# A change to a kernel

A Trainium2 kernel in Tile. Each change is traced through the code before it is run; then its result is given, and at the end why.

## The inputs

From the reference program:

~~~python
D_MODEL = 1024
BATCH = 1
SEQ = 1024
DEPTH = 1
N_MIXERS = 2
N_A_LAYERS = (DEPTH + N_MIXERS - 1) // N_MIXERS
N_B_LAYERS = DEPTH // N_MIXERS
A_HEADS = D_MODEL // 128
A_HEAD_DIM = 128
A_V_DIM = 128
Q_RANK = 256
KV_RANK = 256
IDX_HEADS = 8
IDX_DIM = 64
TOPK_MAX = 256
Q_BLOCK = 128
A_IN = Q_RANK + KV_RANK + IDX_DIM + IDX_HEADS
NUM_BUCKETS = 32
MAX_DISTANCE = 128
G_HEADS = 4
G_KD = D_MODEL // 2
G_VD = D_MODEL
G_DK = G_KD // G_HEADS
G_DV = G_VD // G_HEADS
G_RANK = 16
GATE_TAU = 16.0
CHUNK = 64
B_IN = 2 * G_KD + 2 * G_VD + G_RANK
D_FF = 2816
CONV_WIDTH = 3
EPS = 1e-6
kernel_name = "hybrid_dsa_gla_convffn"
_drawn_inputs = setup_inputs
def setup_inputs(seed: int = 0) -> dict:
    key = jax.random.key(seed)
    ks = iter(jax.random.split(key, 40))
    f32 = jnp.float32
    def w(shape, fan_in):
        return jax.random.normal(next(ks), shape, f32) * fan_in ** -0.5
    def gain(shape):
        return 1.0 + 0.05 * jax.random.normal(next(ks), shape, f32)
    def small(shape, s=0.02):
        return s * jax.random.normal(next(ks), shape, f32)
    nA, nB = N_A_LAYERS, N_B_LAYERS
    return {
        "x": jax.random.normal(next(ks), (BATCH, SEQ, D_MODEL), f32),
        "c": jax.random.normal(next(ks), (BATCH, D_MODEL), f32),
        "rel_bias": small((NUM_BUCKETS, A_HEADS), 0.2),
        "a_w_in": w((nA, D_MODEL, A_IN), D_MODEL),
        "a_g_cq": gain((nA, Q_RANK)),
        "a_g_ckv": gain((nA, KV_RANK)),
        "a_w_uq": w((nA, Q_RANK, A_HEADS * A_HEAD_DIM), Q_RANK),
        "a_w_uk": w((nA, A_HEADS, A_HEAD_DIM, KV_RANK), A_HEAD_DIM),
        "a_w_uv": w((nA, A_HEADS, KV_RANK, A_V_DIM), KV_RANK),
        "a_w_qi": w((nA, Q_RANK, IDX_HEADS * IDX_DIM), Q_RANK),
        "a_w_o": w((nA, A_HEADS * A_V_DIM, D_MODEL), A_HEADS * A_V_DIM),
        "b_w_in": w((nB, D_MODEL, B_IN), D_MODEL),
        "b_w_g2": w((nB, G_RANK, G_KD), G_RANK),
        "b_b_g": small((nB, G_KD)),
        "b_g_norm": gain((nB, G_VD)),
        "b_w_o": w((nB, G_VD, D_MODEL), G_VD),
        "ada_w": w((DEPTH, D_MODEL, 6 * D_MODEL), D_MODEL),
        "ada_b": small((DEPTH, 6 * D_MODEL)),
        "g_mix": gain((DEPTH, D_MODEL)),
        "g_ffn": gain((DEPTH, D_MODEL)),
        "f_w_in": w((DEPTH, D_MODEL, 2 * D_FF), D_MODEL),
        "f_conv_w": w((DEPTH, CONV_WIDTH, D_FF), CONV_WIDTH),
        "f_conv_b": small((DEPTH, D_FF)),
        "f_w_out": w((DEPTH, D_FF, D_MODEL), D_FF),
        "g_final": gain((D_MODEL,)),
    }
def setup_inputs(seed=0):
    import zlib
    import numpy as np
    out = dict(_drawn_inputs(seed))
    spreads = {}
    factors = {'rel_bias': 4.442, 'a_g_cq': 4.461, 'a_g_ckv': 3.092, 'g_mix': 3.35, 'f_conv_b': 6.658}
    for name, (base, spread) in spreads.items():
        noise = np.random.default_rng([zlib.crc32(name.encode()), seed]).standard_normal(out[name].shape)
        drawn = base * np.exp(spread * noise) if base else spread * noise
        out[name] = __import__('jax').numpy.asarray(drawn.astype(out[name].dtype))
    for name, factor in factors.items():
        out[name] = (out[name] * factor).astype(out[name].dtype)
    return out
~~~

## The kernel

This version passes the check below. Parts that the changes do not touch are left out, as marked.

~~~python
import heapq
import math
from contextlib import ExitStack
import numpy as np
import concourse.bass as bass
import concourse.tile as tile
from concourse import mybir
F = mybir.dt.float32
R = mybir.dt.float32r
U = mybir.dt.uint32
BF = mybir.dt.bfloat16
AF = mybir.ActivationFunctionType
OP = mybir.AluOpType
T, D, P = 1024, 1024, 128
NT, KD = T // P, D // P
H, HD, RANK = 8, 128, 256
IH, ID = 8, 64
A_IN = 584
NSEL = 256
DFF = 2816
NF = DFF // P
EPS = 1e-6
MASKED = -1.0e30
NEAR = 2 * P
NSLOT = 35
PASSES = 5
FILL_A = 4
FILL_1 = (3, 8, 13, 18, 23, 28)
FILL_2 = (0, 2, 4, 6, 8, 10)
SPLIT = 6
LAGS = ((0, 0), (1, 2), (2, 3), (3, 4))
STEPS_D = (0, 2, 4, 6, 8, 10, 12, 14, 16, 18)
STEEP = 2.0 ** 26
TOPK_STEPS = 26
ADA_AT, ADA_STEP = 10, 0.9
ON_ACT = (5, 7)
WO_AT = (24, 32, 38, 41, 44, 46, 48, 49)
I32 = mybir.dt.int32
LATER = (1.5, 3.0, 1.5)
LEAD = 2
D_LAG = 3
APART = 5
END_DVE = {(1, 0), (1, 1), (3, 0), (3, 1), (5, 0), (5, 1), (7, 1)}
END_LATER = (0.6, 1.9, 0.9, 1.4)
LOAD_AT = (3, 3)
FO_AT = (2, 4, 7)
def body(ctx, tc, a):
    nc = tc.nc
    pe, act, dve, pool = nc.tensor, nc.scalar, nc.vector, nc.gpsimd
    const = ctx.enter_context(tc.tile_pool(name="const", bufs=1))
    big_pool = ctx.enter_context(tc.tile_pool(name="big", bufs=2))
    slots = ctx.enter_context(tc.tile_pool(name="slots", bufs=NSLOT))
    dram = ctx.enter_context(tc.tile_pool(name="dram", bufs=1, space=bass.MemoryType.DRAM))
    ctx.enter_context(tc.manual_schedule())
    psum_ctx = ctx.enter_context(ExitStack())
    psum = psum_ctx.enter_context(tc.tile_pool(name="psum", bufs=4, space=bass.MemoryType.PSUM))
    def big(shape, dt, name):
        return big_pool.tile(shape, dt, name=name, tag="big")
    def slot(shape, dt, name):
        return slots.tile(shape, dt, name=name, tag="slot")
    def bank2(name):
        return psum.tile([P, 1024], F, name=name, tag="ps")
    def col(n, name, dt=F):
        return const.tile([P, n], dt, name=name)
    def cyc(n, name, bufs, dt=F):
        return const.tile([P, n], dt, name=name, tag=name, bufs=bufs)
    def split(dst_h, dst_l, src, low):
        act.copy(dst_h, src)
        low.tensor_tensor(dst_l, src, dst_h.bitcast(F), op=OP.subtract)
    def three(out, lh, ll, rh, rl, first, last):
        pe.matmul(out, lh, rh, start=first, stop=False)
        pe.matmul(out, lh, rl, start=False, stop=False)
        pe.matmul(out, ll, rh, start=False, stop=last)
    def pipelined(units, order):
        depth = max(lag for _, lag in order)
        for r in range(len(units) + depth):
            for s, lag in order:
                if 0 <= r - lag < len(units):
                    units[r - lag][s]()
    small = const.tile([P, 8 + 48 + 16 + 4 + 22 * 4 + 6 + 8], F, name="small")
    nc.sync.dma_start(small, a["small"])
    c_t = small[:, 0:8]
    adab = small[:, 8:56]
    gmix = small[:, 56:64]
    gffn = small[:, 64:72]
    gcq = small[:, 72:74]
    gckv = small[:, 74:76]
    convw = small[:, 76:142]
    convb = small[:, 142:164]
    zval = small[:, 164:170]
    iota8 = small[:, 170:178]
    ident = const.tile([P, P], F, name="ident")
    nc.sync.dma_start(ident, a["ident"])
    misc, misc_end = slot([P, 1024], F, "misc"), [0]
    def mis(n, dt=F):
        o = misc_end[0]
        misc_end[0] = o + n
        v = misc[:, o:o + n]
        return v if dt == F else v.bitcast(dt)
    tri = mis(P)
    ones = const.tile([P, P], F, name="ones")
    pool.memset(ones, 1.0)
    mhalf = col(1, "mhalf")
    pool.memset(mhalf, -0.5)
    cond = col(8, "cond")
    act.activation(cond, c_t, AF.Silu)
    def ada_load(m, k):
        w = slot([P, 1024], F, f"ada{m}_{k}")
        nc.sync.dma_start(w, a["ada_w"][k * P:(k + 1) * P, m * D:(m + 1) * D])
        return w
    def ada_step(acc, w, k):
        if k == 0:
            dve.tensor_scalar(acc, w, cond[:, 0:1], None, op0=OP.mult)
        else:
            dve.scalar_tensor_tensor(acc, w, cond[:, k:k + 1], acc, op0=OP.mult, op1=OP.add)
    def ada_cols(acc, m, name):
        ps = bank2("adac")
        for k in range(KD):
            pe.matmul(ps[:, k:k + 1], acc[:, k * P:(k + 1) * P], ones[:, 0:1], start=True, stop=True)
        out = col(8, name)
        dve.tensor_tensor(out, ps[:, 0:8], adab[:, m * 8:(m + 1) * 8], op=OP.add)
        return out
    def ada_row(acc, m, name):
        row = slot([P, 1024], F, name)
        nc.sync.dma_start(row, bass.AP(tensor=a["ada_b"].tensor, offset=a["ada_b"].offset + m * D,
                                       ap=[[0, P], [1, D]]))
        ps = bank2("adar")
        for j in range(2):
            pe.matmul(ps[:, j * 512:(j + 1) * 512], ones, acc[:, j * 512:(j + 1) * 512], start=True, stop=True)
        dve.tensor_tensor(row, ps, row, op=OP.add)
        return row
    def ada_all(m):
        acc = slot([P, 1024], F, f"acc{m}")
        for k in range(KD):
            ada_step(acc, ada_load(m, k), k)
        return acc
    ada = {}
    def ada_piece(m, k):
        if k == 0:
            ada[m] = slot([P, 1024], F, f"acc{m}")
        ada_step(ada[m], ada_load(m, k), k)
    def rstd(ss, n, width, name):
        t = cyc(width, name, 4)
        dve.tensor_scalar(t, ss, 1.0 / n, EPS, op0=OP.mult, op1=OP.add)
        r = cyc(width, name + "r", 4)
        pool.tensor_tensor(r, t, mhalf.to_broadcast([P, width]), op=OP.pow)
        return r
    def bc(cols):
        return cols[:, :, None].to_broadcast([P, cols.shape[-1], P])
    def norm(src):
        ss = cyc(1, "ss", 4)
        xn = slot([P, 1024], F, "xn")
        act.activation(xn, src, AF.Square, accum_out=ss)
        rs = rstd(ss, D, 1, "rx")
        dve.tensor_scalar(xn, src, rs, None, op0=OP.mult)
        return xn
    def modulate_t(xn, amul, shift, out_h, out_l, low):
        ps = bank2("xt")
        for k in range(KD):
            pe.transpose(ps[:, k * P:(k + 1) * P], xn[:, k * P:(k + 1) * P], ident)
        t = slot([P, KD, P], F, "ht")
        dve.tensor_tensor(t, ps.rearrange("p (k t) -> p k t", k=KD), bc(amul), op=OP.mult)
        dve.tensor_tensor(t, t, bc(shift), op=OP.add)
        split(out_h, out_l, t, low)
    x_in, xns, hts = {}, {}, {}
    def load_x(t):
        x_in[t] = slot([P, 1024], F, f"x{t}")
        nc.sync.dma_start(x_in[t], a["x"][t * P:(t + 1) * P, :])
    def to_ht(t):
        ps = bank2("xt")
        for k in range(KD):
            pe.transpose(ps[:, k * P:(k + 1) * P], xns[t][:, k * P:(k + 1) * P], ident)
        hts[t] = slot([P, KD, P], R, "h_h"), slot([P, KD, P], R, "h_l")
        split(*hts[t], ps.rearrange("p (k t) -> p k t", k=KD), dve)
    load_x(0)
    load_x(1)
    acc_sc = slot([P, 1024], F, "acc1")
    ada_w = [ada_load(1, k) for k in range(KD)]
    win = [slot([P, A_IN], F, f"win{k}") for k in range(KD)]
    for k in range(KD):
        nc.sync.dma_start(win[k], a["a_w_in"][k * P:(k + 1) * P, :])
    nc.sync.dma_start(tri, a["tri"])
    load_x(2)
    load_x(3)
    xns[0] = norm(x_in[0])
    xns[1] = norm(x_in[1])
    to_ht(0)
    to_ht(1)
    for k in range(KD):
        ada_step(acc_sc, ada_w[k], k)
    sc_m = ada_cols(acc_sc, 1, "sc_m")
# ... lines 192 to 195 left out
    for k in range(KD):
        act.activation(win_h[:, k], win[k], AF.Copy, scale=a_m[:, k:k + 1])
        dve.scalar_tensor_tensor(win_l[:, k], win[k], a_m[:, k:k + 1], win_h[:, k].bitcast(F),
                                 op0=OP.mult, op1=OP.subtract)
    acc_sh = slot([P, 1024], F, "acc0")
    sh_row = slot([P, A_IN], F, "shrow")
    def shift_row():
        sh_m = ada_cols(acc_sh, 0, "sh_m")
        part = slot([P, A_IN], F, "part")
        for k in range(KD):
            if k == 0:
                dve.tensor_scalar(part, win[k], sh_m[:, 0:1], None, op0=OP.mult)
            else:
                dve.scalar_tensor_tensor(part, win[k], sh_m[:, k:k + 1], part, op0=OP.mult, op1=OP.add)
        return part
    def shift_row2(part):
        ps = bank2("shr")
        pe.matmul(ps[:, 0:256], ones, part[:, 0:256], start=True, stop=True)
        pe.matmul(ps[:, 512:840], ones, part[:, 256:584], start=True, stop=True)
        act.copy(sh_row[:, 0:256], ps[:, 0:256])
        act.copy(sh_row[:, 256:584], ps[:, 512:840])
    cq_h, cq_l, ck_h, ck_l = {}, {}, {}, {}
    ki_h = slot([P, 1024], R, "kih")
    ki_l = slot([P, 1024], R, "kil")
# ... lines 220 to 223 left out
    def a_mm(t):
        h_h, h_l = hts[t]
        ps_a[t] = ps = bank2("win")
        for o0, c0, n in ((0, 0, 256), (512, 256, 328)):
            for k in range(KD):
                three(ps[:, o0:o0 + n], h_h[:, k], h_l[:, k], win_h[:, k, c0:c0 + n], win_l[:, k, c0:c0 + n],
                      k == 0, k == KD - 1)
    raws = {}
    def a_raw(t):
        ps = ps_a[t]
        raws[t] = raw = slot([P, A_IN], F, "raw")
        if t < 4:
            act.copy(raw[:, 0:256], ps[:, 0:256])
            act.copy(raw[:, 256:584], ps[:, 512:840])
        else:
            dve.tensor_tensor(raw[:, 0:256], ps[:, 0:256], sh_row[:, 0:256], op=OP.add)
            dve.tensor_tensor(raw[:, 256:584], ps[:, 512:840], sh_row[:, 256:584], op=OP.add)
    def a_norm(t):
        raw = raws[t]
        ss = cyc(2, "ss2", 4)
        cn_a[t] = cn = slot([P, 640], F, "cn")
        if t < 4:
# ... lines 246 to 248 left out
        rs = rstd(ss, RANK, 2, "rc")
        act.copy(cn[:, 512:640].rearrange("p (r j) -> p r j", r=2),
                 raw[:, None, 512:576].to_broadcast([P, 2, ID]))
        dve.tensor_scalar(cn[:, 0:256], raw[:, 0:256], rs[:, 0:1], None, op0=OP.mult)
        dve.tensor_scalar(cn[:, 256:512], raw[:, 256:512], rs[:, 1:2], None, op0=OP.mult)
        wi = cyc(IH, "wi", 2)
        dve.tensor_scalar(wi, raw[:, 576:584], c_w, None, op0=OP.mult)
        dve.scalar_tensor_tensor(w_abs[:, t], wi, -1.0, wi, op0=OP.mult, op1=OP.max)
        dve.tensor_scalar(w_sgn[:, t], wi, 0.0, 2.0, op0=OP.is_ge, op1=OP.mult)
        dve.tensor_scalar(w_sgn[:, t], w_sgn[:, t], -1.0, None, op0=OP.add)
    def a_ct(t):
        cn = cn_a[t]
        hf, o = divmod(t, 4)
        if o == 0:
            for d, nm in ((cq_h, "cqh"), (cq_l, "cql"), (ck_h, "ckh"), (ck_l, "ckl")):
                d[hf] = slot([P, 2, 512], R, f"{nm}{hf}")
        pt = bank2("ct")
        for j in range(5):
            pe.transpose(pt[:, j * P:(j + 1) * P], cn[:, j * P:(j + 1) * P], ident)
        cs = slot([P, 4, P], F, "cs")
        for j, g in ((0, gcq), (2, gckv)):
            dve.tensor_tensor(cs[:, j:j + 2], pt[:, j * P:(j + 2) * P].rearrange("p (k t) -> p k t", k=2),
                              bc(g), op=OP.mult)
        sl = slice(o * P, (o + 1) * P)
        split(cq_h[hf][:, :, sl], cq_l[hf][:, :, sl], cs[:, 0:2], dve)
        split(ck_h[hf][:, :, sl], ck_l[hf][:, :, sl], cs[:, 2:4], dve)
        ts = slice(t * P, (t + 1) * P)
        act.copy(ki_h[:, ts], pt[:, 512:640])
        dve.tensor_tensor(ki_l[:, ts], pt[:, 512:640], ki_h[:, ts].bitcast(F), op=OP.subtract)
    def load_w2(src, c0, name):
        w = slot([P, 2, 512], F, name)
        nc.sync.dma_start(w, src.rearrange("(k p) n -> p k n", p=P)[:, :, c0:c0 + 512])
        wh = slot([P, 2, 512], R, name + "h")
        wl = slot([P, 2, 512], R, name + "l")
        split(wh, wl, w, pool)
        return wh, wl
    w_now = {}
    def prep(key):
        name, g = key
        w_now[key] = load_w2(a[name], g * 512, f"{name}{g}")
    wq = []
    def early():
        wq.extend(load_w2(a["a_w_qi"], 0, "wqi"))
        prep(("w_uv", 0))
        prep(("w_uv", 1))
# ... lines 294 to 296 left out
    def a_in(t):
        if t < NT:
            xns[t] = norm(x_in[t])
# ... lines 300 to 321 left out
    a_raw(3)
    shift_row2(part)
    to_ht(6)
    a_in(7)
    a_norm(0)
    a_mm(5)
    a_norm(1)
    to_ht(7)
    a_raw(4)
    a_ct(0)
    a_norm(2)
    a_mm(6)
    early()
    a_ct(1)
    a_norm(3)
    a_raw(5)
    a_norm(4)
    a_ct(2)
    a_mm(7)
    a_ct(3)
    a_norm(5)
    a_raw(6)
    kt = big([P, H, T], F, "kt")
    vv = big([P, NT, H * HD], F, "vv")
    wq_h, wq_l = wq
    def unit_kq(name, g, h, dst, ch, cl, scale):
        wh, wl = w_now[name, g]
        ps = bank2("kp")
        for hf in range(2):
            for k in range(2):
                three(ps[:, hf * 512:(hf + 1) * 512], wh[:, k, h * P:(h + 1) * P], wl[:, k, h * P:(h + 1) * P],
                      ch[hf][:, k], cl[hf][:, k], k == 0, k == 1)
        if scale:
            act.activation(dst, ps, AF.Copy, scale=scale)
        else:
            act.copy(dst, ps)
    def unit_v(g, t):
        wh, wl = w_now["w_uv", g]
        ps = bank2("vp")
        for j in range(2):
            hf, o = divmod(t + j, 4)
            for k in range(2):
                sl = slice(o * P, (o + 1) * P)
                three(ps[:, j * 512:(j + 1) * 512], ck_h[hf][:, k, sl], ck_l[hf][:, k, sl],
                      wh[:, k], wl[:, k], k == 0, k == 1)
        act.copy(vv[:, t:t + 2, g * 512:(g + 1) * 512], ps.rearrange("p (j n) -> p j n", j=2))
    qt = {}
    fill = []
    for t0 in (0, 4):
        for g in range(2):
            for t in (t0, t0 + 2):
                fill.append((("w_uv", g), lambda g=g, t=t: unit_v(g, t)))
    for g in range(2):
        for h in range(4):
            fill.append((("w_ukt", g), lambda g=g, h=h: unit_kq("w_ukt", g, h, kt[:, 4 * g + h], ck_h, ck_l, None)))
    for g in range(2):
        for h in range(4):
            fill.append((("w_uq", g), lambda g=g, h=h: unit_kq("w_uq", g, h, qt[4 * g + h], cq_h, cq_l, HD ** -0.5)))
    keys = [("w_uv", 0), ("w_uv", 1), ("w_ukt", 0), ("w_ukt", 1), ("w_uq", 0), ("w_uq", 1)]
    def run_fill():
        key, f = fill.pop(0)
        f()
        i = keys.index(key)
        if all(k != key for k, _ in fill) and i + 3 < len(keys):
            prep(keys[i + 3])
    qi = [slot([P, 1024], R, f"qi{h}") for h in range(IH)]
    def q_idx(hf):
        t0 = 256 if hf == 0 else 0
        for j in range(4):
            ps = bank2("qi")
            ta, tb = qi[2 * j], qi[2 * j + 1]
            o = ps[:, t0:512]
            for k in range(2):
                three(o, wq_h[:, k, j * P:(j + 1) * P], wq_l[:, k, j * P:(j + 1) * P],
                      cq_h[hf][:, k, t0:], cq_l[hf][:, k, t0:], k == 0, k == 1)
            v = slice(hf * 512 + t0, hf * 512 + 512)
            act.copy(ta[0:64, v], o[0:64])
            act.copy(tb[64:128, v], o[64:128])
            dve.tensor_tensor(ta[64:128, v], o[0:64], ta[0:64, v].bitcast(F), op=OP.subtract)
            dve.tensor_tensor(tb[0:64, v], o[64:128], tb[64:128, v].bitcast(F), op=OP.subtract)
    relb = slot([32, H], F, "relb")
    nc.sync.dma_start(relb, a["rel_bias"])
    oneh = slot([32, 384], F, "oneh")
    nc.sync.dma_start(oneh, a["onehot"])
    ps = bank2("rb")
    pe.matmul(ps[0:H, 0:384], relb, oneh, start=True, stop=True)
    line = slot([H, 384], F, "line")
    act.copy(line, ps[0:H, 0:384])
    skew = dram.tile([H, P, 384], F, name="skew")
    nc.sync.dma_start(skew, line[:, None, :].to_broadcast([H, P, 384]))
    a_ct(4)
    q_idx(0)
    a_norm(6)
    a_raw(7)
    a_ct(5)
    run_fill()
    a_norm(7)
    run_fill()
    a_ct(6)
    run_fill()
    a_ct(7)
    run_fill()
    prep(("w_ukt", 0))
    q_idx(1)
    order = slot([P, 1024], F, "order")
    nc.sync.dma_start(order, bass.AP(tensor=a["order"].tensor, offset=a["order"].offset, ap=[[0, P], [1, T]]))
    score = {}
    def b_unit(t, h):
        n = (t + 1) * P
        n2 = max(n - 512, 256) if n > 512 else 0
        sc = score[t]
        ps = bank2("ix")
        q = qi[h][:, t * P:(t + 1) * P]
        for c0, w in ((0, min(n, 512)), (512, n2)):
            if w:
                pe.matmul(ps[:, c0:c0 + w], q, ki_h[:, c0:c0 + w], start=True, stop=False)
                pe.matmul(ps[:, c0:c0 + w], q, ki_l[:, c0:c0 + w], start=False, stop=True)
        rl = slot([P, 1024], F, "rl")
        act.activation(rl[:, :n], ps[:, :n], AF.Relu, scale=w_abs[:, t, h:h + 1])
        dve.scalar_tensor_tensor(sc[:, :n], rl[:, :n], w_sgn[:, t, h:h + 1], (sc if h else order)[:, :n],
                                 op0=OP.mult, op1=OP.add)
        if h == IH - 1:
            dve.tensor_tensor(sc[:, t * P:n], sc[:, t * P:n], tri, op=OP.add)
    def b_pair(t):
        score[t] = slot([P, 1024], F, f"score{t}")
        score[t + 1] = slot([P, 1024], F, f"score{t + 1}")
        return [lambda h=h, u=u: b_unit(u, h) for h in range(IH) for u in (t, t + 1)]
    def exact(tiles, thr):
        m = len(tiles)
# ... lines 451 to 457 left out
        def count(op, lim):
            for i, t in enumerate(tiles):
                n = (t + 1) * P
                s = lim if isinstance(lim, float) else lim[:, i:i + 1]
                dve.tensor_scalar(eq[:, :n], score[t][:, :n], s, 0.0, op0=op, op1=OP.add,
                                  accum_out=cnt[:, i:i + 1])
# ... lines 464 to 483 left out
    def topk(tiles, passes):
# ... lines 485 to 495 left out
        pool.tensor_scalar(sd, mv[:, :, 1], 1e-30, None, op0=OP.add)
        pool.tensor_tensor(sd, sd, half.to_broadcast([P, m]), op=OP.pow)
        pt = mis(2 * m).rearrange("p (two m) -> p two m", two=2)
        lo = mis(2 * m).rearrange("p (two m) -> p two m", two=2)
        hi = mis(2 * m).rearrange("p (two m) -> p two m", two=2)
        thr, cnt = pt[:, 0], pt[:, 1]
        t1 = mis(m)
        nthr = mis(m)
# ... lines 504 to 534 left out
        def wide(mask):
            return mask[:, None, :].to_broadcast([P, 2, m])
# ... lines 537 to 584 left out
        tot = const.tile([1, 1], F, name="tk_tot", tag="tk_tot")
        pool.tensor_reduce(out=tot, in_=bads, axis=mybir.AxisListType.C, op=OP.add)
        toti = const.tile([1, 1], I32, name="tk_toti", tag="tk_toti")
# ... lines 588 to 598 left out
    o_sb = {}
    po_t = {}
    rsum_t = {}
    mns, near = {}, []
    def load_near():
        for i in range(2):
            near.append(slot([P, 4, NEAR], F, f"near{i}"))
            nc.sync.dma_start(near[i], bass.AP(tensor=skew.tensor, offset=skew.offset + 4 * i * P * 384 + 127,
                                               ap=[[383, P], [P * 384, 4], [1, NEAR]]))
    def make_mn(t, i):
        mns[t, i] = mn = slot([P, 4, NEAR], F, "mn")
        nb = near[i]
        if t < 2:
            if t == 1:
                pool.tensor_copy(mn[:, :, :P], nb[:, :, :P])
            j0 = 0 if t == 0 else P
            pool.tensor_tensor(mn[:, :, j0:j0 + P], nb[:, :, P:], tri[:, None, :].to_broadcast([P, 4, P]), op=OP.add)
        else:
            n = (t + 1) * P
            pool.tensor_tensor(mn, nb, score[t][:, None, n - NEAR:n].to_broadcast([P, 4, NEAR]), op=OP.add)
    def small_d(h):
        st = {}
        at = ((0, 0, P), (1, P, 2 * P))
        def qk():
            st["ps"] = ps = bank2("sm")
            for t, c0, n in at:
                pe.matmul(ps[:, c0:c0 + n], qt[h][:, t * P:t * P + P], kt[:, h, 0:n], start=True, stop=True)
            st["lg"] = lg = slot([P, 1024], F, "lg")
            mx = cyc(2, "mx", 4)
            st["rs"] = rs = cyc(4, "rsm", 4)
            for t, c0, n in at:
                dve.tensor_tensor_reduce(out=lg[:, c0:c0 + n], in0=ps[:, c0:c0 + n],
                                         in1=mns[t, h // 4][:, h % 4, :n], scale=-1.0,
                                         scalar=3.0e38, op0=OP.add, op1=OP.min, accum_out=mx[:, t:t + 1])
            for t, c0, n in at:
                act.activation(lg[:, c0:c0 + n], lg[:, c0:c0 + n], AF.Exp, bias=mx[:, t:t + 1], scale=-1.0,
                               accum_out=rs[:, t:t + 1])
            if h == 0:
                for t in range(2):
                    o_sb[t] = slot([P, H, HD], F, f"o{t}")
        def tr():
            for k in range(3):
                pe.transpose(st["ps"][:, 512 + k * P:512 + (k + 1) * P], st["lg"][:, k * P:(k + 1) * P], ident)
            act.copy(st["lg"][:, 512:896], st["ps"][:, 512:896])
            dve.reciprocal(st["rs"][:, 2:4], st["rs"][:, 0:2])
        def pv():
            for t, c0, n in at:
                po = st["ps"][:, t * P:t * P + HD]
                for k in range(t + 1):
                    pe.matmul(po, st["lg"][:, 512 + c0 + k * P:512 + c0 + (k + 1) * P],
                              vv[:, k, h * HD:(h + 1) * HD], start=k == 0, stop=k == t)
                act.activation(o_sb[t][:, h], po, AF.Copy, scale=st["rs"][:, 2 + t:3 + t])
        return qk, tr, pv
    def interleave(work, gen, steps, first=0):
        done = 0
        for i, f in enumerate(work):
            f()
            while gen is not None and done < (i + 1 - first) * steps / (len(work) - first):
                done += 1
                if next(gen, 0) == 0:
                    gen = None
        return gen
    def drain(gen):
        if gen is not None:
            for _ in gen:
                pass
    smalls = [small_d(h) for h in range(H)]
    def emit(h, stage):
        return [smalls[h][stage]] if 0 <= h < H else []
    def with_fills(work, at):
        out = []
        for i, f in enumerate(work):
            out += [f] + [run_fill] * at.count(i)
        return out
    for f in with_fills(b_pair(2) + b_pair(4), FILL_1):
        f()
# ... lines 675 to 677 left out
    def make_small():
        for h in range(H):
            qt[h] = slot([P, T], F, f"q{h}")
        load_near()
        for t in range(2):
            for i in range(2):
                make_mn(t, i)
# ... lines 685 to 691 left out
    def stages_d(t, h):
        n = (t + 1) * P
        nn = min(n, NEAR)
        far = n - nn
        st = {}
        def qk():
            pl = bank2("l")
            for c0 in range(0, n, 512):
                w = min(512, n - c0)
                pe.matmul(pl[:, c0:c0 + w], qt[h][:, t * P:(t + 1) * P], kt[:, h, c0:c0 + w], start=True, stop=True)
            mn = mns[t, h // 4][:, h % 4]
            lg = slot([P, 1024], F, "lg")
            st["lg"] = lg
            mx = cyc(2, "mx", 4)
            dve.tensor_tensor_reduce(out=lg[:, far:n], in0=pl[:, far:n], in1=mn[:, :nn], scale=-1.0, scalar=3.0e38,
                                     op0=OP.add, op1=OP.min, accum_out=mx[:, 0:1])
            m = mx[:, 0:1]
            if far:
                dve.tensor_tensor_reduce(out=lg[:, :far], in0=pl[:, :far], in1=score[t][:, :far], scale=-1.0,
                                         scalar=mx[:, 0:1], op0=OP.add, op1=OP.min, accum_out=mx[:, 1:2])
                m = mx[:, 1:2]
            if h == 0:
                rsum_t[t] = cyc(H, "rsum", 4)
            act.activation(lg[:, :n], lg[:, :n], AF.Exp, bias=m, scale=-1.0, accum_out=rsum_t[t][:, h:h + 1])
        def tr():
            lg = st["lg"]
            pt = bank2("pt")
            for k in range(t + 1):
                pe.transpose(pt[:, k * P:(k + 1) * P], lg[:, k * P:(k + 1) * P], ident)
            st["p"] = slot([P, 1024], F, "ptb")
            act.copy(st["p"][:, :n], pt[:, :n])
        def pv():
            if h == 0:
                po_t[t] = bank2("o")
            po = po_t[t]
            for k in range(t + 1):
                pe.matmul(po[:, h * HD:(h + 1) * HD], st["p"][:, k * P:(k + 1) * P], vv[:, k, h * HD:(h + 1) * HD],
                          start=k == 0, stop=k == t)
        def fin():
            if h == H - 1:
                po = po_t[t]
                rinv = cyc(H, "rinv", 2)
                dve.reciprocal(rinv, rsum_t[t])
                o_sb[t] = slot([P, H, HD], F, f"o{t}")
                dve.tensor_tensor(o_sb[t], po.rearrange("p (h v) -> p h v", h=H),
                                  rinv[:, :, None].to_broadcast([P, H, HD]), op=OP.mult)
        return [qk, tr, pv, fin]
    units = [stages_d(t, h) for t in range(2, NT) for h in range(H)]
    wo = []
    def prep_wo(gt_m):
        k = len(wo)
        w = slot([P, 1024], F, f"wo{k}")
        nc.sync.dma_start(w, a["w_o"][k * P:(k + 1) * P, :])
        pool.tensor_tensor(w, w, gt_m, op=OP.mult)
        wh = slot([P, 1024], R, f"woh{k}")
        wl = slot([P, 1024], R, f"wol{k}")
        split(wh, wl, w, pool)
        wo.append((wh, wl))
    side = {}
    def at(r, f):
        side.setdefault(r, []).append(f)
    r = ADA_AT
    for m, nm in ((2, "gt_m"), (3, "sh_f"), (4, "sc_f"), (5, "gt_f")):
        for k in range(KD):
            at(int(r), lambda m=m, k=k: ada_piece(m, k))
            r += ADA_STEP
        done = ada_row if m in (2, 5) else ada_cols
        at(int(r) + 3, lambda m=m, nm=nm, done=done: ada.__setitem__(nm, done(ada[m], m, nm)))
    for r in WO_AT:
        at(r, lambda: prep_wo(ada["gt_m"]))
    for t in range(NT):
        for i in range(2):
            if t >= 2:
# ... lines 765 to 786 left out
    def load_xr(t):
        x_r[t] = slot([P, 1024], F, f"xr{t}")
        nc.sync.dma_start(x_r[t], a["x"][t * P:(t + 1) * P, :])
    def w0(t):
        if t == 0:
            load_xr(0)
        if t + 1 < NT:
            load_xr(t + 1)
        pt = bank2("ot")
        for k in range(KD):
            pe.transpose(pt[:, k * P:(k + 1) * P], o_sb[t][:, k], ident)
        o_h = slot([P, KD, P], R, "o_h")
        o_l = slot([P, KD, P], R, "o_l")
        ost[t] = o_h, o_l
        split(o_h, o_l, pt.rearrange("p (k t) -> p k t", k=KD), dve)
    def w1(t):
        o_h, o_l = ost[t]
        ps = bank2("wo")
        for j in range(2):
            js = slice(j * 512, (j + 1) * 512)
            for k in range(KD):
                three(ps[:, js], o_h[:, k], o_l[:, k], wo[k][0][:, js], wo[k][1][:, js], k == 0, k == KD - 1)
        x1[t] = x_r[t]
        dve.tensor_tensor(x1[t], ps, x_r[t], op=OP.add)
        xn1[t] = norm(x1[t])
    comb = {}
    def comb_big(names):
        t = big([P, 4, 4, 512], R, "comb")
        for i, nm in enumerate(names):
            h, l = t[:, 2 * i], t[:, 2 * i + 1]
            comb[nm] = (lambda k, h=h: h[:, k]), (lambda k, l=l: l[:, k]), h, l
    def w2a(t, halves):
        hf, o = divmod(t, 4)
        hm[t] = g = slot([P, KD, P], F, f"hm{t}")
        for k in range(KD):
            pe.transpose(halves[k // 4][:, k % 4], xn1[t][:, k * P:(k + 1) * P], ident)
        for i in range(2):
            ks = slice(4 * i, 4 * i + 4)
            dve.tensor_tensor(g[:, ks], halves[i], bc(ada["a_f"][:, ks]), op=OP.mult)
        dve.tensor_tensor(g, g, bc(sh_f), op=OP.add)
    def w2b(t):
        hf, o = divmod(t, 4)
        g = hm[t]
        plain, other = ("b11", "s4") if hf == 0 else ("b22", "s3")
        sl = slice(o * P, (o + 1) * P)
        base = g[:, 4 * hf:4 * hf + 4]
        ph, plo = comb[plain][2][:, :, sl], comb[plain][3][:, :, sl]
        act.copy(ph, base)
        oh, olo = comb[other][2][:, :, sl], comb[other][3][:, :, sl]
        diff = slot([P, 4, P], F, "diff")
        dve.tensor_tensor(diff, g[:, 4 - 4 * hf:8 - 4 * hf], base, op=OP.subtract)
        act.copy(oh, diff)
        pool.tensor_tensor(plo, base, ph.bitcast(F), op=OP.subtract)
        pool.tensor_tensor(olo, diff, oh.bitcast(F), op=OP.subtract)
    raw, pair, fo = {}, {}, {}
    def load_up(c, j):
        raw[c, j] = w = slot([P, 2, 4, P], F, f"fw{c}_{j}")
        nc.sync.dma_start(w, a["f_w_in"][c, :, j].rearrange("p (h k m) -> p h k m", h=2, k=4))
    def blk(n, k):
        return n, k
    prods = [
        (blk(1, 1), None, None, "s4"),
# ... lines 849 to 856 left out
    def prep_sum(c, i):
        b0, b1, op, _ = prods[i]
        pair[c, i] = None
        if b1 is None:
            wsum[c, i] = raw[c, b0[0]][:, b0[1]]
        else:
            wsum[c, i] = ring[:, nsum[0] % 2]
            nsum[0] += 1
            pool.tensor_tensor(wsum[c, i], raw[c, b0[0]][:, b0[1]], raw[c, b1[0]][:, b1[1]], op=op)
    def prep_split(c, i):
        if (c, i) not in pair:
            prep_sum(c, i)
        pair[c, i] = w = slot([P, 2, 4, P], R, f"pr{c}_{i}")
        split(w[:, 0], w[:, 1], wsum[c, i], pool)
    def load_down(c):
        fo[c] = [slot([P, 1024], F, f"fo{c}")]
        nc.sync.dma_start(fo[c][0], a["f_w_out"][c * P:(c + 1) * P, :])
    def scale_down(c):
        pool.tensor_tensor(fo[c][0], fo[c][0], ada["gt_f"], op=OP.mult)
    def prep_down(c):
        w = fo[c][0]
        wh = slot([P, 1024], R, f"foh{c}")
        wl = slot([P, 1024], R, f"fol{c}")
        split(wh, wl, w, pool)
        fo[c] = wh, wl
    ut, vt, st, gs, bank_of = {}, {}, {}, {}, {}
    def bank(name):
        return banks.tile([P, 512], F, name=name, tag="bk")
    def product(c, i):
        bank_of[c, i] = ps = bank(f"m{i}")
        w = pair[c, i]
        rh, rl = comb[prods[i][3]][:2]
        for k in range(4):
            three(ps, w[:, 0, k], w[:, 1, k], rh(k), rl(k), k == 0, k == 3)
    lo_t, hi_t = slice(0, 512), slice(512, 1024)
    def after(c, i):
        m = bank_of.get((c, i))
        if i == 1:
            vt[c] = slot([P, T], F, "v")
            act.copy(vt[c][:, hi_t], m)
            dve.tensor_tensor(vt[c][:, lo_t], bank_of[c, 0], vt[c][:, hi_t], op=OP.add)
        elif i == 2:
            ut[c] = slot([P, T], F, "u")
            act.copy(ut[c][:, lo_t], m)
        elif i == 3:
            u, v = ut[c], vt[c]
# ... lines 903 to 908 left out
        elif i == 5:
            u = ut[c]
            dve.tensor_tensor(u[:, lo_t], m, u[:, lo_t], op=OP.add)
            cw = [convw[:, j * NF + c:j * NF + c + 1] for j in range(3)]
            st[c] = s = slot([P, T], F, "conv")
            act.activation(s, u, AF.Identity, bias=convb[:, c:c + 1], scale=cw[2])
            def taps():
                dve.scalar_tensor_tensor(s[:, 1:], u[:, :T - 1], cw[1], s[:, 1:], op0=OP.mult, op1=OP.add)
                dve.scalar_tensor_tensor(s[:, 2:], u[:, :T - 2], cw[0], s[:, 2:], op0=OP.mult, op1=OP.add)
                act.activation(s, s, AF.Gelu)
            later(LATER[0], taps)
        elif i == 6:
            v = vt[c]
            dve.tensor_tensor(v[:, hi_t], m, v[:, hi_t], op=OP.add)
            def gate():
                s = st[c]
                dve.tensor_tensor(s, s, v, op=OP.mult)
                g_h = slot([P, T], R, "g_h")
                act.copy(g_h, s)
                def low():
                    g_l = slot([P, T], R, "g_l")
                    dve.tensor_tensor(g_l, s, g_h.bitcast(F), op=OP.subtract)
                    gs[c] = g_h, g_l
                later(LATER[2], low)
            later(LATER[1], gate)
    def down_unit(cs, t, j):
        ps = bank("dn")
        js = slice(j * 512, (j + 1) * 512)
        tt = slice(t * P, (t + 1) * P)
        for c in cs:
            three(ps, gs[c][0][:, tt], gs[c][1][:, tt], fo[c][0][:, js], fo[c][1][:, js], c == cs[0], c == cs[-1])
        dve.tensor_tensor(x1[t][:, js], ps, x1[t][:, js], op=OP.add)
    clock, events, serial = [0.0], [], [0]
    def later(dt, f):
        serial[0] += 1
        heapq.heappush(events, (clock[0] + dt, serial[0], f))
    def on_pe(dur, f):
        while events and events[0][0] <= clock[0]:
            heapq.heappop(events)[2]()
        f()
        clock[0] += dur
    fin = {}
    def square(t, j):
        if j == 0:
            fin[t] = slot([P, 1024], F, "y"), slot([P, 1024], F, "sq"), cyc(2, "ss2", 4), cyc(2, "rc", 4), cyc(2, "rcr", 4)
        y, sq, ss, m, _ = fin[t]
        js = slice(j * 512, (j + 1) * 512)
        act.activation(sq[:, js], x1[t][:, js], AF.Square, scale=D ** -0.5, accum_out=ss[:, j:j + 1])
        if (t, j) not in END_DVE:
            pool.tensor_tensor(y[:, js], x1[t][:, js], gfin[:, js], op=OP.mult)
    def finish(t):
        y, _, ss, m, rs = fin[t]
        pool.tensor_scalar(m[:, 0:1], ss[:, 0:1], ss[:, 1:2], EPS, op0=OP.add, op1=OP.add)
        pool.tensor_tensor(rs[:, 0:1], m[:, 0:1], mhalf, op=OP.pow)
        def scale():
            whole = t < NT - 1
            for js in [slice(0, D)] if whole else [slice(0, 512), slice(512, D)]:
                if (t, js.stop // 512 - 1) in END_DVE:
                    dve.scalar_tensor_tensor(y[:, js], x1[t][:, js], rs[:, 0:1], gfin[:, js], op0=OP.mult, op1=OP.mult)
                else:
                    act.activation(y[:, js], y[:, js], AF.Copy, scale=rs[:, 0:1])
                (nc.sync if whole or js.start else nc.scalar).dma_start(a["out"][t * P:(t + 1) * P, js], y[:, js])
        later(END_LATER[2 + t % 2], scale)
    comb_big(("b11", "s4"))
    comb_big(("b22", "s3"))
    for r in range(NT):
        w0(r)
        if r == NT - 2:
            load_up(0, 1)
        if r == NT - 1:
            ring = slot([P, 2, 4, P], F, "ring")
            prep_split(0, 0)
            prep_sum(0, 1)
            prep_split(0, 1)
        if r >= 1:
            w1(r - 1)
        if r >= 2:
            pt = bank2("xt").rearrange("p (i k t) -> p i k t", i=2, k=4)
            w2a(r - 2, [pt[:, 0], pt[:, 1]])
            w2b(r - 2)
    w1(NT - 1)
    psum_ctx.close()
    banks = ctx.enter_context(tc.tile_pool(name="banks", bufs=8, space=bass.MemoryType.PSUM))
    def two_banks():
        return [bank("xt").rearrange("p (k t) -> p k t", k=4) for _ in range(2)]
    sums = {}
    terms = {"s1": (0, 4), "s7": (4, 4), "s6": (0, 0)}
    def sum_tile(nm, o):
        if o == 0:
            sums[nm] = [slot([P, 2, 512], F, f"{nm}s{i}") for i in range(2)]
        sl = slice(o * P, (o + 1) * P)
        x, y = terms[nm]
        for i in range(2):
            dve.tensor_tensor(sums[nm][i][:, :, sl], hm[o][:, x + 2 * i:x + 2 * i + 2],
                              hm[4 + o][:, y + 2 * i:y + 2 * i + 2], op=OP.add)
    def sum_split(nm):
        h, lo = [], []
        for i in range(2):
            h.append(slot([P, 2, 512], R, f"{nm}h{i}"))
            lo.append(slot([P, 2, 512], R, f"{nm}l{i}"))
            act.copy(h[i], sums[nm][i])
            dve.tensor_tensor(lo[i], sums[nm][i], h[i].bitcast(F), op=OP.subtract)
        comb[nm] = (lambda k: h[k // 2][:, k % 2]), (lambda k: lo[k // 2][:, k % 2])
    load_up(1, 1)
    w2a(NT - 2, two_banks())
    product(0, 0)
    load_up(0, 0)
# ... lines 1016 to 1023 left out
    product(0, 1)
    w2a(NT - 1, two_banks())
    product(1, 0)
    after(0, 1)
# ... lines 1028 to 1060 left out
    def run_plan(now):
        while plan and plan[0][0] <= now:
            _, _, f, arg = plan.pop(0)
            f(*arg)
    def steps(p):
        c, i = seq[p]
        q = p + LEAD
        for n in range(p, min(q + 2, len(seq))):
            if seq[n] not in summed:
                summed.add(seq[n])
                prep_sum(*seq[n])
        for n in range(p, min(q + 1, len(seq))):
            if seq[n] not in prepared:
                prepared.add(seq[n])
                prep_split(*seq[n])
        run_plan(7 * c + i)
# ... lines 1077 to 1089 left out
    gfin = slot([P, 1024], F, "gfin")
    nc.sync.dma_start(gfin, bass.AP(tensor=a["g_final"].tensor, offset=a["g_final"].offset, ap=[[0, P], [1, D]]))
    while nd < apart:
        on_pe(0.64, lambda: down_unit(downs[nd][:1], *downs[nd][1:]))
# ... lines 1094 to 1097 left out
    for t in range(NT):
        cs = [NF - 1] if t < APART else [NF - 2, NF - 1]
        for j in range(2):
            on_pe(0.64 * len(cs), lambda: down_unit(cs, t, j))
# ... lines 1102 to 1106 left out
def _constants():
    dist = 255 - np.arange(384)
    n = np.maximum(dist, 0)
    ratio = np.log(np.maximum(n, 1).astype(np.float32) / np.float32(16)) / np.float32(math.log(8.0))
    large = np.minimum(16 + (ratio * 16).astype(np.int32), 31)
    bucket = np.where(n < 16, n, large)
    hot = (np.arange(32)[:, None] == bucket[None, :]).astype(np.float32)
    hot[31] -= 1.0
    tri = np.where(np.arange(P)[None, :] > np.arange(P)[:, None], MASKED, 0.0).astype(np.float32)
    return {"ident": np.eye(P, dtype=np.float32), "tri": tri, "onehot": hot, "dens": _quantiles()[1],
            "order": (-1.2e-38 * (1 + np.arange(T))).astype(np.float32)}
def _quantiles():
    n = (np.arange(2, NT)[None, :] * P + np.arange(P)[:, None] + 1).astype(np.float64)
    lo, hi = np.full(n.shape, -6.0), np.full(n.shape, 6.0)
    erf = np.vectorize(math.erf)
    for _ in range(50):
        mid = (lo + hi) / 2
        above = 0.5 * (1 - erf(mid / math.sqrt(2.0))) * n > NSEL
        lo, hi = np.where(above, mid, lo), np.where(above, hi, mid)
    d = n * np.exp(-lo * lo / 2) / math.sqrt(2 * math.pi)
    return lo.astype(np.float32), d.astype(np.float32)
def _arrays(i):
    c = np.ascontiguousarray
    def cols(v, n):
        return v.reshape(n, P).T
    small = np.concatenate([
# ... lines 1133 to 1135 left out
        np.tile(np.arange(8, dtype=np.float32), (P, 1))], axis=1)
# ... lines 1137 to 1148 left out
def kernel(**inputs):
    import concourse.bacc as bacc
    from concourse.bass_utils import run_bass_kernel_spmd
    arrays = _arrays({k: np.asarray(v) for k, v in inputs.items()})
    nc = bacc.Bacc("TRN2", target_bir_lowering=False, num_devices=1)
    aps = {k: nc.dram_tensor(f"in_{k}", v.shape, mybir.dt.from_np(v.dtype), kind="ExternalInput").ap()
           for k, v in arrays.items()}
    aps["out"] = nc.dram_tensor("out_0", (T, D), F, kind="ExternalOutput").ap()
    with tile.TileContext(nc) as tc, ExitStack() as ctx:
        body(ctx, tc, aps)
    r = run_bass_kernel_spmd(nc, [{f"in_{k}": v for k, v in arrays.items()}], core_ids=[0])
    return r.results[0]["out_0"].reshape(1, T, D)
~~~

## The check

Each version is built for the chip and then run in the instruction-level simulator with its race detector on. The run must end, and the outputs must be finite and agree with the reference within bounds. A version can fail by a data race, a semaphore race, a deadlock, NaN or inf, wrong values, a read of memory that it has not written, or a refusal by the build. The simulator fills memory that was never written with NaN and refuses most reads of bytes that still belong to an earlier tile. Tile gives a tile its slot at its first write; tiles of one tag take their slots in the order in which the code first writes them, while other ready work may be reordered; a deadlock over slots is found when the kernel is built.

## Change 1, to the kernel above

~~~diff
--- before.py
+++ after.py
@@ -53,13 +53,15 @@
     dram = ctx.enter_context(tc.tile_pool(name="dram", bufs=1, space=bass.MemoryType.DRAM))
     ctx.enter_context(tc.manual_schedule())
     psum_ctx = ctx.enter_context(ExitStack())
-    psum = psum_ctx.enter_context(tc.tile_pool(name="psum", bufs=4, space=bass.MemoryType.PSUM))
+    psum = psum_ctx.enter_context(tc.tile_pool(name="psum", bufs=3, space=bass.MemoryType.PSUM))
     def big(shape, dt, name):
         return big_pool.tile(shape, dt, name=name, tag="big")
     def slot(shape, dt, name):
         return slots.tile(shape, dt, name=name, tag="slot")
     def bank2(name):
         return psum.tile([P, 1024], F, name=name, tag="ps")
+    def bank1(name):
+        return psum.tile([P, 512], F, name=name, tag="one", bufs=2)
     def col(n, name, dt=F):
         return const.tile([P, n], dt, name=name)
     def cyc(n, name, bufs, dt=F):
@@ -114,7 +116,7 @@
         else:
             dve.scalar_tensor_tensor(acc, w, cond[:, k:k + 1], acc, op0=OP.mult, op1=OP.add)
     def ada_cols(acc, m, name):
-        ps = bank2("adac")
+        ps = bank1("adac")
         for k in range(KD):
             pe.matmul(ps[:, k:k + 1], acc[:, k * P:(k + 1) * P], ones[:, 0:1], start=True, stop=True)
         out = col(8, name)
@@ -154,14 +156,6 @@
         rs = rstd(ss, D, 1, "rx")
         dve.tensor_scalar(xn, src, rs, None, op0=OP.mult)
         return xn
-    def modulate_t(xn, amul, shift, out_h, out_l, low):
-        ps = bank2("xt")
-        for k in range(KD):
-            pe.transpose(ps[:, k * P:(k + 1) * P], xn[:, k * P:(k + 1) * P], ident)
-        t = slot([P, KD, P], F, "ht")
-        dve.tensor_tensor(t, ps.rearrange("p (k t) -> p k t", k=KD), bc(amul), op=OP.mult)
-        dve.tensor_tensor(t, t, bc(shift), op=OP.add)
-        split(out_h, out_l, t, low)
     x_in, xns, hts = {}, {}, {}
     def load_x(t):
         x_in[t] = slot([P, 1024], F, f"x{t}")
@@ -346,25 +340,25 @@
     wq_h, wq_l = wq
     def unit_kq(name, g, h, dst, ch, cl, scale):
         wh, wl = w_now[name, g]
-        ps = bank2("kp")
         for hf in range(2):
+            ps = bank1("kp")
             for k in range(2):
-                three(ps[:, hf * 512:(hf + 1) * 512], wh[:, k, h * P:(h + 1) * P], wl[:, k, h * P:(h + 1) * P],
+                three(ps, wh[:, k, h * P:(h + 1) * P], wl[:, k, h * P:(h + 1) * P],
                       ch[hf][:, k], cl[hf][:, k], k == 0, k == 1)
-        if scale:
-            act.activation(dst, ps, AF.Copy, scale=scale)
-        else:
-            act.copy(dst, ps)
+            half_t = dst[:, hf * 512:(hf + 1) * 512]
+            if scale:
+                act.activation(half_t, ps, AF.Copy, scale=scale)
+            else:
+                act.copy(half_t, ps)
     def unit_v(g, t):
         wh, wl = w_now["w_uv", g]
-        ps = bank2("vp")
-        for j in range(2):
-            hf, o = divmod(t + j, 4)
+        for u in (t, t + 1):
+            ps = bank1("vp")
+            hf, o = divmod(u, 4)
             for k in range(2):
                 sl = slice(o * P, (o + 1) * P)
-                three(ps[:, j * 512:(j + 1) * 512], ck_h[hf][:, k, sl], ck_l[hf][:, k, sl],
-                      wh[:, k], wl[:, k], k == 0, k == 1)
-        act.copy(vv[:, t:t + 2, g * 512:(g + 1) * 512], ps.rearrange("p (j n) -> p j n", j=2))
+                three(ps, ck_h[hf][:, k, sl], ck_l[hf][:, k, sl], wh[:, k], wl[:, k], k == 0, k == 1)
+            act.copy(vv[:, u, g * 512:(g + 1) * 512], ps)
     qt = {}
     fill = []
     for t0 in (0, 4):
@@ -388,7 +382,7 @@
     def q_idx(hf):
         t0 = 256 if hf == 0 else 0
         for j in range(4):
-            ps = bank2("qi")
+            ps = bank1("qi")
             ta, tb = qi[2 * j], qi[2 * j + 1]
             o = ps[:, t0:512]
             for k in range(2):
@@ -403,7 +397,7 @@
     nc.sync.dma_start(relb, a["rel_bias"])
     oneh = slot([32, 384], F, "oneh")
     nc.sync.dma_start(oneh, a["onehot"])
-    ps = bank2("rb")
+    ps = bank1("rb")
     pe.matmul(ps[0:H, 0:384], relb, oneh, start=True, stop=True)
     line = slot([H, 384], F, "line")
     act.copy(line, ps[0:H, 0:384])
@@ -721,20 +715,21 @@
             st["p"] = slot([P, 1024], F, "ptb")
             act.copy(st["p"][:, :n], pt[:, :n])
         def pv():
-            if h == 0:
-                po_t[t] = bank2("o")
-            po = po_t[t]
+            if h % 4 == 0:
+                po_t[t] = bank1("o")
+            po = po_t[t][:, h % 4 * HD:(h % 4 + 1) * HD]
             for k in range(t + 1):
-                pe.matmul(po[:, h * HD:(h + 1) * HD], st["p"][:, k * P:(k + 1) * P], vv[:, k, h * HD:(h + 1) * HD],
+                pe.matmul(po, st["p"][:, k * P:(k + 1) * P], vv[:, k, h * HD:(h + 1) * HD],
                           start=k == 0, stop=k == t)
         def fin():
-            if h == H - 1:
-                po = po_t[t]
-                rinv = cyc(H, "rinv", 2)
-                dve.reciprocal(rinv, rsum_t[t])
+            if h == 0:
                 o_sb[t] = slot([P, H, HD], F, f"o{t}")
-                dve.tensor_tensor(o_sb[t], po.rearrange("p (h v) -> p h v", h=H),
-                                  rinv[:, :, None].to_broadcast([P, H, HD]), op=OP.mult)
+            if h % 4 == 3:
+                h4 = slice(h - 3, h + 1)
+                rinv = cyc(4, "rinv", 4)
+                dve.reciprocal(rinv, rsum_t[t][:, h4])
+                dve.tensor_tensor(o_sb[t][:, h4], po_t[t].rearrange("p (h v) -> p h v", h=4),
+                                  rinv[:, :, None].to_broadcast([P, 4, HD]), op=OP.mult)
         return [qk, tr, pv, fin]
     units = [stages_d(t, h) for t in range(2, NT) for h in range(H)]
     wo = []
@@ -983,8 +978,7 @@
         if r >= 1:
             w1(r - 1)
         if r >= 2:
-            pt = bank2("xt").rearrange("p (i k t) -> p i k t", i=2, k=4)
-            w2a(r - 2, [pt[:, 0], pt[:, 1]])
+            w2a(r - 2, [bank1("xt").rearrange("p (k t) -> p k t", k=4) for _ in range(2)])
             w2b(r - 2)
     w1(NT - 1)
     psum_ctx.close()
~~~

### Trace

1. Hunks, in order.
 - The pool `psum` goes from `bufs=4` to `bufs=3`, and `bank1` is new: `[P, 512]` fp32, tag `one`, `bufs=2`.
 - `ada_cols` moves from `bank2` to `bank1`.
 - `modulate_t` is removed.
 - `unit_kq` uses one `bank1` per half `hf`, each evacuated to `dst[:, hf*512:(hf+1)*512]`.
 - `unit_v` uses one `bank1` per tile `u`, evacuated to `vv[:, u, g*512:...]`.
 - `q_idx` and the relative-bias product `rb` move to `bank1`.
 - `stages_d.pv` allocates a `bank1` at `h % 4 == 0` and rebinds `po_t[t]`. `fin` allocates `o_sb[t]` at `h == 0` and evacuates four heads at `h % 4 == 3`, with `rinv` now `cyc(4, "rinv", 4)`.
 - In the tail loop, `w2a` gets two `bank1` views in place of one `bank2`.

2. PSUM space. `ps` takes 3 x 1024 x 4 = 12,288 bytes per partition and `one` takes 2 x 512 x 4 = 4,096. The sum is 16,384 bytes, exactly the 8 banks of 2 KiB that the Trainium skill's PSUM page gives. `banks` with 8 buffers opens only after `psum_ctx.close()`. The space fits.

3. `ada_cols`. The matmuls write `ps[:, k:k + 1]` for k = 0..7, and DVE reads `ps[:, 0:8]`. All are inside 512 columns and all eight are written first. Each column is a group of its own with `start=True, stop=True`. A later start clears status bits in the bank but not data, and nothing accumulates afterwards, so the columns stand.

4. `unit_kq`. For `hf=0` six matmuls go to the whole bank with start on the first (`k == 0`) and stop on the last. ScalarE then copies to `dst[:, 0:512]`. For `hf=1` a second tile goes to `dst[:, 512:1024]`. `kt[:, 4 * g + h]` and `qt[...]` are both `[P, T]`, so the two halves cover the destination. Two tiles are requested from two slots, and each is released by its own copy, which needs nothing later. No slot cycle follows.

5. `unit_v`. For t=0, u = 0, 1; for t=6, u = 6, 7 with `hf=1` and o = 2, 3. `sl` selects 128 columns, the output is `[P, 512]`, and `vv[:, u, g * 512:(g + 1) * 512]` has the same size. The fill list steps t by 2, so all eight tiles are covered.

6. `q_idx` and `rb`. `o = ps[:, t0:512]` ends at column 512, and `ps[0:H, 0:384]` is also inside the bank. Both read only what the matmuls wrote. `w2a` takes views `[P, 4, P]` of 512 columns. Its eight transposes fill `halves[0][:, 0..3]` and `halves[1][:, 0..3]` before DVE reads either. Two tiles fit two slots.

7. `modulate_t`. No printed line calls it: `to_ht` and `w2a` do that work. Lines left out cannot be searched for a call.

8. `pv` and `fin`: which object does `po_t[t]` name when `fin` reads it? The stages are `[qk, tr, pv, fin]`, indices 0 to 3. The only four-stage table is `LAGS = ((0, 0), (1, 2), (2, 3), (3, 4))`, pairs of stage and lag as `pipelined` unpacks them: `for s, lag in order: ... units[r - lag][s]()`. The call itself is in the left-out lines 765 to 786, but the table fits these units and `small_d` has only three stages.

9. First trips, t=2, with units 0 to 7 for h = 0 to 7.
 - Round 3: `pv` of unit 0. `po_t[2]` = tile A, columns 0:128 written.
 - Round 4: `pv` of unit 1 writes A 128:256, then `fin` of unit 0 allocates `o_sb[2]`.
 - Round 6: `pv` of unit 3 writes A 384:512, then `fin` of unit 2 does nothing.
 - Round 7: `pv` is unit 7 - 3 = 4, so h=4 and `h % 4 == 0`: `po_t[2] = bank1("o")` rebinds the key to tile B, and B columns 0:128 are written. Next in the same round, `fin` is unit 7 - 4 = 3, so h=3: `dve.tensor_tensor(o_sb[t][:, h4], po_t[t].rearrange(...), ...)` looks up `po_t[2]` and finds B.

10. What that read covers. `rearrange("p (h v) -> p h v", h=4)` spans all 512 columns of B. Only 0:128 have been written under B, and they hold head 4. Columns 128:512 get their first B write in rounds 8, 9 and 10. The read is emitted before those writes, and Tile derives dependencies from the order of emission, so it cannot wait for them. The physical bank earlier belonged to tiles of tag `one` such as `vp` or `kp`, so those 384 columns still belong to an earlier tile. A is never read.

11. Would the old code have met this? It allocated once per t, and its sole read was at `h == H - 1`. At that round `pv` already belonged to (t+1, h=0), which binds another key, `po_t[t + 1]`. The key kept the banks apart. The same holds now for h=7: `fin` of (2, 7) reads `po_t[2]` = B, complete, while `pv` of (3, 0) binds `po_t[3]`. So only the middle of each t is hit, once for each t = 2..7.

12. Could the in-round order save it? Only if stage 3 ran before stage 2 within a round. `LAGS` lists `(2, 3)` before `(3, 4)`, and `pipelined` walks the table in order. The lags differ by one, so the two calls land in the same round on every t.

13. Remaining pieces. `rsum_t[t][:, h4]` at h=3 reads columns written by `qk` of h = 0..3, rounds 0 to 3, which is complete. `rinv` is `[P, 4]`, broadcast to `[P, 4, HD]`, matching `o_sb[t][:, h4]`. Its tag has one size. `o_sb[t]` gets its slot at its first write, now at h=3, so it occupies one of 35 slots four rounds earlier; the total cannot be formed with lines missing. `adac` may take the second `one` slot while an `o` is live; its release needs only its own matmuls and the DVE add. A's accessors end at `pv` of h=3, so B's slot does not wait for the misdirected `fin`. No cycle shows.

14. Weighing. The space, the split evacuations and the tail banks close. The rebinding of `po_t[t]` at h=4, ahead of `fin` of h=3 in round 7, does not close: DVE reads 384 columns that tile B has not written. It is fixed by emission order, so it should occur on any schedule. The expected form is a refused read of bytes of an earlier tile. Wrong values would follow only if that read were let through. The reservation is the unprinted call that applies `LAGS`.

Verdict before the run: it reads memory that it has not written, or goes out of bounds (chance of passing: 8 in 100).

### Result

The version read memory that it had not written, or went out of bounds.

~~~text
RuntimeError: Attempt to read data for psum tensor o_2728 (id: 156) accessed memory that's potentially conflicting with
  - kp_2221 (line 64, 
~~~

## Trying a fix

Steps 8 to 10 found this fault. The message's psum tensor o_2728 is tile B, bound by pv at h=4 before fin of h=3 looks up po_t[t]; kp_2221 is the earlier tile of tag one under its unwritten columns. The message is cut after "line 64,".

~~~diff
--- before.py
+++ after.py
@@ -717,6 +717,6 @@
         def pv():
             if h % 4 == 0:
-                po_t[t] = bank1("o")
-            po = po_t[t][:, h % 4 * HD:(h % 4 + 1) * HD]
+                po_t[t, h // 4] = bank1("o")
+            po = po_t[t, h // 4][:, h % 4 * HD:(h % 4 + 1) * HD]
             for k in range(t + 1):
                 pe.matmul(po, st["p"][:, k * P:(k + 1) * P], vv[:, k, h * HD:(h + 1) * HD],
@@ -729,5 +729,5 @@
                 rinv = cyc(4, "rinv", 4)
                 dve.reciprocal(rinv, rsum_t[t][:, h4])
-                dve.tensor_tensor(o_sb[t][:, h4], po_t[t].rearrange("p (h v) -> p h v", h=4),
+                dve.tensor_tensor(o_sb[t][:, h4], po_t[t, h // 4].rearrange("p (h v) -> p h v", h=4),
                                   rinv[:, :, None].to_broadcast([P, 4, HD]), op=OP.mult)
         return [qk, tr, pv, fin]
~~~

With the key (t, h // 4), fin of h=3 reads tile A, whose four heads are written by then, and fin of h=7 reads B. A now lives until that read, so both slots of tag one are held briefly. With no `adac` tile in between, the next `o` tile waits only for a `fin` emitted four rounds earlier. The risks are an adac tile emitted between pv and fin, and o_sb[t] taking one of 35 slots four rounds sooner; both rest on left-out lines but look likely to hold. Chance of passing: 87 in 100.

The patched version passed the check.

The run confirms the cause and that the patch cures the fault: `fin` now reads the tile that `pv` filled for the same four heads. The one-bank tiles of the change all stay, and no order is added beyond the true dependency. The forecast's guesses at left-out lines, the `adac` timing and the earlier `o_sb[t]` slot, produced no deadlock. The patched version was not run on a chip. The printed code shows no other key with this slip.

## Why change 1 failed

The rule comes from the check's text: most reads of bytes that still belong to an earlier tile are refused. In the passing kernel one `bank2("o")` per t, read only at `h == H - 1`, kept every rebinding on another key.

A chip would give wrong values (not run): for each t from 2, head 0 would be made from head 4's sums and heads 1 to 3 from stale PSUM, by the code alone.

The trace in hindsight. The forecast was right. Steps 9 and 10 decided it: the round-7 lookup and the 384 unwritten columns. Step 10 even named `kp` as a possible earlier owner.

Step 11 is too wide in "At that round `pv` already belonged to (t+1, h=0)". For t=7 there is no t=8: the 48 units end there, and that round has no `pv`. Its conclusion stands.

Step 8 rested on the left-out call that applies `LAGS`; the result agrees with that reading. The slot timing in step 13 and the unseen calls of `modulate_t` in step 7 rested on lines left out; the patched version keeps the early `o_sb[t]` and the removal, and passed.

To carry over. When one accumulator per key becomes several and a later pipeline stage looks it up by that key, run one round at the stage lags and check that the producer's next rebinding does not come before the consumer's read.
